# A change to a kernel

A Trainium2 kernel in Tile for eight cores. Each change is traced through the code before it is run; then its result is given, and at the end why.

## The inputs

From the reference program:

~~~python
D_MODEL = 1024
BATCH = 1
SEQ = 256
DEPTH = 1
CHUNK = 64
Q_BLOCK = 128
N_MEM = 256
EPS = 1e-6
A_HEADS = 4
A_QK_DIM = 64
A_V_DIM = 2 * A_QK_DIM
A_WIDTH = A_HEADS * A_V_DIM
REL_BUCKETS = 32
REL_MAX_DIST = 128
POOL_WINDOWS = (2, 4, 8, 16)
POOL_GROUPS = len(POOL_WINDOWS)
POOL_GROUP_DIM = 128
POOL_WIDTH = POOL_GROUPS * POOL_GROUP_DIM
SSD_HEADS = 8
SSD_HEAD_DIM = 64
SSD_WIDTH = SSD_HEADS * SSD_HEAD_DIM
SSD_GROUPS = 2
SSD_STATE = 64
SSD_CONV = 4
SSD_CONV_CH = SSD_WIDTH + 2 * SSD_GROUPS * SSD_STATE
N_BRANCH = 3
COL_Q = 0
COL_K = COL_Q + A_HEADS * 2 * A_QK_DIM
COL_V = COL_K + A_HEADS * 2 * A_QK_DIM
COL_POOL = COL_V + A_WIDTH
COL_Z = COL_POOL + POOL_WIDTH
COL_XBC = COL_Z + SSD_WIDTH
COL_DT = COL_XBC + SSD_CONV_CH
COL_GATE = COL_DT + SSD_HEADS
IN_COLS = COL_GATE + N_BRANCH * D_MODEL
X_HEADS = 4
X_HEAD_DIM = 64
X_WIDTH = X_HEADS * X_HEAD_DIM
N_EGROUPS = 4
EXPERTS_PER_GROUP = 4
N_EXPERTS = N_EGROUPS * EXPERTS_PER_GROUP
EXPERT_TOPK = 2
~~~

The reference program's inputs, by name, type and shape, before any split over the cores:

~~~text
x: bfloat16 [1, 256, 1024]
mem: bfloat16 [1, 256, 1024]
w_in: bfloat16 [1, 1024, 6408]
b_gate: bfloat16 [1, 3072]
lam_q1: bfloat16 [1, 64]
lam_k1: bfloat16 [1, 64]
lam_q2: bfloat16 [1, 64]
lam_k2: bfloat16 [1, 64]
attn_subln_g: bfloat16 [1, 128]
rel_bias_table: bfloat16 [32, 4]
w_pool_group: bfloat16 [1, 4, 128, 128]
pool_scale: bfloat16 [1, 512]
ssd_conv_w: bfloat16 [1, 4, 768]
ssd_conv_b: bfloat16 [1, 768]
ssd_dt_bias: bfloat16 [1, 8]
ssd_A_log: bfloat16 [1, 8]
ssd_D: bfloat16 [1, 8]
ssd_norm_g: bfloat16 [1, 512]
w_branch: bfloat16 [1, 3, 512, 1024]
w_mix_out: bfloat16 [1, 1024, 1024]
g_mix: bfloat16 [1, 1024]
g_xattn: bfloat16 [1, 1024]
g_mem: bfloat16 [1, 1024]
w_xq: bfloat16 [1, 1024, 256]
w_xkv: bfloat16 [1, 1024, 512]
w_xo: bfloat16 [1, 256, 1024]
g_moe: bfloat16 [1, 1024]
w_router_group: bfloat16 [1, 1024, 4]
b_router_group: bfloat16 [1, 4]
w_router_expert: bfloat16 [1, 1024, 16]
b_router_expert: bfloat16 [1, 16]
w_exp_gate: bfloat16 [1, 16, 1024, 512]
w_exp_up: bfloat16 [1, 16, 1024, 512]
w_exp_down: bfloat16 [1, 16, 512, 1024]
g_final: bfloat16 [1024]
~~~

## The kernel

This version passes the check below. Parts that the changes do not touch are left out, as marked.

~~~python
import ml_dtypes
import numpy as np
import concourse.bass as bass
import concourse.tile as tile
from concourse import mybir
BF = mybir.dt.bfloat16
F32 = mybir.dt.float32
ALU = mybir.AluOpType
ACTF = mybir.ActivationFunctionType
ET = mybir.EngineType
AX = mybir.AxisListType
G8 = [list(range(8))]
EPS = 1e-6
COL_Q, COL_K, COL_V, COL_POOL, COL_Z, COL_XBC = 0, 512, 1024, 1536, 2048, 2560
COL_DT, COL_GATE = 3328, 3336
ALLC = ("core_a", "core_b", "hbm")
def input_shard_spec():
    return {
        "w_branch": (None, None, None, ALLC),
        "w_xkv": (None, None, ALLC),
        "ssd_dt_bias": (None, ALLC),
        "ssd_A_log": (None, ALLC),
# ... lines 23 to 31 left out
def _bucket(rel):
    n = abs(rel)
    side = 16 if rel > 0 else 0
    if n < 8:
        return side + n
    for b, lo in ((15, 91), (14, 64), (13, 46), (12, 32), (11, 23), (10, 16), (9, 12), (8, 8)):
        if n >= lo:
            return side + b
# ... lines 40 to 77 left out
    pcf = np.zeros((8, 128, 258), np.float32)
# ... lines 79 to 85 left out
def kernel(tc, ins, outs):
    nc = tc.nc
    out = outs[0]
    C = {k: nc.inline_tensor(v, name="cst_" + k) for k, v in _consts().items()}
    pe, dve, act, pool, sp = nc.tensor, nc.vector, nc.scalar, nc.gpsimd, nc.sync
    with tc.sbuf_pool(name="sb", bufs=1) as sb, tc.psum_pool(name="pp", bufs=8) as pp, tc.tile_pool(
        name="dr", bufs=1, space=bass.MemoryType.DRAM
    ) as dr:
        cur = [sb]
        def T(name, shape, dt=F32, **kw):
            return cur[0].tile(shape, dt, name=name, **kw)
        def Tm(name, shape, dt=F32):
            return sb.tile(shape, dt, name=name)
        early_cm = tc.sbuf_pool(name="early", bufs=1)
        def PS(dt=F32):
            return pp.tile([128, 512 if dt == F32 else 1024], dt, name="ps", tag="ps")
# ... lines 102 to 112 left out
        if True:
            sems = {id(t): s for t, s in zip(shared, cc.sems)}
            def send(dst, src, **kw):
                inc = cc.remote_dma_broadcast_einops(dst[:], src, remote_sem=sems[id(dst)], **kw)
                cc.wait_inc(sems[id(dst)], inc, acquire=[dst[:]])
# ... lines 118 to 139 left out
            gg = pid // 4
            def wslice(name, off, n, tl=None, o=0):
                if tl is None:
                    tl = T(name, [128, 8, n], BF)
                sp.dma_start(
                    out=tl[:, :, o : o + n], in_=w_in[0, :, bass.ds(off, n)].rearrange("(p k) d -> p k d", k=8)
                )
                return tl
            w_A = T("w_A", [128, 8, 128], BF)
            wslice("", COL_XBC + pid * 64, 64, w_A, 0)
            wslice("", COL_XBC + 512 + gg * 64, 64, w_A, 64)
            w_dt = wslice("w_dt", COL_DT + pid, 1)
            sp.dma_start(out=cst[:, 0:384], in_=C["cst"][:, :])
            sp.dma_start(out=gmx[:, 1, :], in_=ins["g_mem"][0].rearrange("(p k) -> p k", k=8))
            sc3 = T("sc3", [128, 3], BF)
            for i, n in enumerate(("ssd_dt_bias", "ssd_A_log", "ssd_D")):
                sp.dma_start(out=sc3[:, i : i + 1], in_=ins[n][0:1, 0:1].broadcast_to([128, 1]))
            w_q = wslice("w_q", COL_Q + hh * 128, 128)
            w_B = T("w_B", [128, 8, 128], BF)
            wslice("", COL_Z + pid * 64, 64, w_B, 0)
            wslice("", COL_XBC + 640 + gg * 64, 64, w_B, 64)
            cwA = T("cwA", [128, 2, 5], BF)
            dve.memset(cwA[0:64, 1, :], 0.0)
            dve.memset(cwA[0:64, 1, 3:4], 1.0)
            cw, cb = ins["ssd_conv_w"], ins["ssd_conv_b"]
            def conv_loads(p0, j, off, eng=pool):
                eng.dma_start(
                    out=cwA[p0 : p0 + 64, j, 0:4], in_=cw[0, :, bass.ds(off, 64)].rearrange("j c -> c j"),
                    allow_slow_non_contiguous=True,
                )
                eng.dma_start(out=cwA[p0 : p0 + 64, j, 4:5], in_=cb[0, bass.ds(off, 64)].unsqueeze(1))
            w_k = wslice("w_k", COL_K + hh * 128, 128)
            lamv = T("lamv", [128, 4, 64], BF)
            for i, n in enumerate(("lam_q1", "lam_k1", "lam_q2", "lam_k2")):
                sp.dma_start(out=lamv[:, i, :], in_=ins[n][0:1, :].broadcast_to([128, 64]))
            w_u = wslice("w_u", COL_POOL + hh * 128, 128)
            wgrp = T("wgrp", [128, 128], BF)
            sp.dma_start(out=wgrp[:], in_=ins["w_pool_group"][0, 0, :, :])
            w_v = wslice("w_v", COL_V + hh * 128, 128)
            pscale = T("pscale", [128, 1], BF)
            sp.dma_start(out=pscale[:], in_=ins["pool_scale"][0].unsqueeze(1))
            subg = T("subg", [128, 1], BF)
# ... lines 182 to 198 left out
            KORD = (0, 2, 4, 6, 1, 3, 5, 7)
            def warm_pe(n):
                ps = PS()
                for i in range(n):
                    pe.matmul(ps[:], lhsT=onesb[:, 0:128], rhs=onesb[:], start=True, stop=True)
            def transT_pe(src):
# ... lines 205 to 215 left out
                return pst
            def transT_hl(pst, hT, gf, ks):
                for k in ks:
                    ps = pst[k // 2][:, (k % 2) * 256 : (k % 2) * 256 + 256]
                    act.activation(out=hT[:, k, 0], in_=ps, func=ACTF.Copy, scale=gf[:, k : k + 1])
                    dve.scalar_tensor_tensor(
                        out=hT[:, k, 1], in0=ps, scalar=gf[:, k : k + 1], in1=hT[:, k, 0], op0=ALU.mult, op1=ALU.subtract,
                    )
            def rms_sq(src, name):
                ss = T(name + "ss", [128, 2])
                for i in range(2):
                    act.activation(out=junk[:], in_=src[:, i], func=ACTF.Square, scale=1.0 / 32, accum_out=ss[:, i : i + 1])
                return ss
            def rms_rs(ss, name):
                rs = T(name + "rs", [128, 2])
                dve.tensor_single_scalar(out=rs[:], in_=ss[:], scalar=EPS, op=ALU.add)
                pool.tensor_tensor(out=rs[:], in0=rs[:], in1=mhalf[:, 0:2], op=ALU.pow)
                return rs
            def row_bcast(rs, name, copy=True):
                diag = T(name + "dg", [128, 2, 128])
                ps = PS()
                for i in range(2):
                    dve.tensor_scalar_mul(out=diag[:, i], in0=ident, scalar1=rs[:, i : i + 1])
                    pe.matmul(ps[:, i * 128 : i * 128 + 128], lhsT=ones[:], rhs=diag[:, i], start=True, stop=True)
                if not copy:
                    return ps[:, 0:256]
                rb = T(name, [128, 256])
                act.copy(out=rb[:], in_=ps[:, 0:256])
                return rb
# ... lines 245 to 301 left out
            def gated(d):
                if last[0] is not None:
                    tc.add_manual_dep(
                        d.ins, last[0].ins.name,
                        mybir.DependencyInfo(mybir.DependencyClass.Sync, mybir.DependencyReason.DATA),
                        reason="dma order",
                    )
                last[0], last[1] = last[1], d
            def dep(d, i):
                tc.add_manual_dep(
                    d.ins, i.ins.name,
                    mybir.DependencyInfo(mybir.DependencyClass.Sync, mybir.DependencyReason.DATA),
                    reason="dma order",
                )
                return d
# ... lines 317 to 327 left out
            def mix_load(k2):
                return sp.dma_start(
                    out=wmix[:, 2 * k2 : 2 * k2 + 2],
                    in_=ins["w_mix_out"][0].rearrange("(k p) d -> p k d", p=128)[:, 2 * k2 : 2 * k2 + 2, :],
                )
            gated(mix_load(0))
            def projT(ps, w):
                i = 0
                for k in KORD:
                    for hl in range(2):
                        pe.matmul(ps, lhsT=w[:, k, :], rhs=hT[:, k, hl, :], start=i == 0, stop=i == 15)
                        i += 1
            ps_A = PS()
            ps_dt = PS()
            n = 0
            for k in KORD:
                for hl in range(2):
                    pe.matmul(ps_A[:, 0:256], lhsT=w_A[:, k, :], rhs=hT[:, k, hl, :], start=n == 0, stop=n == 15)
                    for i in range(2):
                        pe.matmul(ps_dt[:, i : i + 1], lhsT=hT[:, k, hl, i * 128 : i * 128 + 128], rhs=w_dt[:, k, :], start=(n == 0 and i == 0), stop=n == 15, skip_group_check=True)
                    n += 1
            ps_rb = PS()
            for i in range(2):
                pe.matmul(ps_rb[:, i * 128 : i * 128 + 128], lhsT=ones[:], rhs=rbdg[:, i], start=True, stop=True)
            rb = T("rb", [128, 256])
            act.copy(out=rb[:], in_=ps_rb[:, 0:256])
            sc3f = T("sc3f", [128, 3])
            dve.tensor_copy(out=sc3f[:], in_=sc3[:])
            dtx = T("dtx", [128, 2])
            dve.tensor_mul(out=dtx[:], in0=ps_dt[:, 0:2], in1=rs[:])
            dve.tensor_scalar(out=dtx[:], in0=dtx[:], scalar1=sc3f[:, 0:1], scalar2=None, op0=ALU.add)
            dab = T("dab", [128, 2])
            act.activation(out=dab[:], in_=dtx[:], func=ACTF.Abs)
            nA = T("nA", [128, 1])
            act.activation(out=nA[:], in_=sc3f[:, 1:2], func=ACTF.Exp)
            act.activation(out=dab[:], in_=dab[:], func=ACTF.Exp, scale=-1.0)
            act.activation(out=dab[:], in_=dab[:], func=ACTF.Ln, bias=1.0)
            cwf = T("cwf", [128, 2, 5])
            xb = T("xb", [128, 2, 259])
            cv = T("cv", [128, 2, 256])
            dve.memset(xb[:, :, 0:3], 0.0)
            def conv(j, ps):
                dve.tensor_single_scalar(out=cwf[:, j], in_=cwA[:, j], scalar=0.5, op=ALU.mult)
                dve.tensor_mul(out=xb[:, j, 3:259], in0=ps[:, 0:256], in1=rb[:])
                dve.tensor_scalar(out=cv[:, j], in0=xb[:, j, 0:256], scalar1=cwf[:, j, 0:1], scalar2=cwf[:, j, 4:5], op0=ALU.mult, op1=ALU.add)
                for tp in range(1, 4):
                    dve.scalar_tensor_tensor(out=cv[:, j], in0=xb[:, j, tp : tp + 256], scalar=cwf[:, j, tp : tp + 1], in1=cv[:, j], op0=ALU.mult, op1=ALU.add)
            ps_q = PS()
            n = 0
            for k in KORD:
                for hl in range(2):
                    pe.matmul(ps_q[:, 0:128], lhsT=w_q[:, k, :], rhs=hT[:, k, hl, bass.ds(off, 128)], start=n == 0, stop=n == 15)
                    n += 1
            conv(0, ps_A)
            rbq = T("rbq", [128, 128])
            pool.tensor_scalar(out=rbq[:], in0=rb[:, 0:128], scalar1=hsel[:, 0:1], scalar2=None, op0=ALU.mult)
            rbq2 = T("rbq2", [128, 128])
            pool.tensor_scalar(out=rbq2[:], in0=rb[:, 128:256], scalar1=hsel[:, 1:2], scalar2=None, op0=ALU.mult)
            pool.tensor_tensor(out=rbq[:], in0=rbq[:], in1=rbq2[:], op=ALU.add)
            dtc = T("dtc", [128, 2])
            dve.scalar_tensor_tensor(out=dtc[:], in0=dtx[:], scalar=0.0, in1=dab[:], op0=ALU.max, op1=ALU.add)
            ac = T("ac", [128, 2])
            dve.tensor_scalar(out=ac[:], in0=dtc[:], scalar1=nA[:], scalar2=-1.0, op0=ALU.mult, op1=ALU.mult)
            acb = T("acb", [128, 2, 128])
            for i in range(2):
                dve.tensor_scalar_mul(out=acb[:, i], in0=ones[:], scalar1=ac[:, i : i + 1])
            ps_B = PS()
            projT(ps_B[:, 0:256], w_B)
            qT = T("qT", [128, 128])
            dve.tensor_mul(out=qT[:], in0=ps_q[:, 0:128], in1=rbq[:])
            dve.tensor_mul(out=xb[:, 1, 3:259], in0=ps_B[:, 0:256], in1=rb[:])
            pool.tensor_single_scalar(out=cwf[:, 1], in_=cwA[:, 1], scalar=0.5, op=ALU.mult)
            th = T("th", [128, 2, 256])
            sl = T("sl", [128, 2, 256])
            tap = [cv[:, 1]]
            act.activation(out=tap[0], in_=xb[:, 1, 0:256], func=ACTF.Identity, scale=cwf[:, 1, 0:1], bias=cwf[:, 1, 4:5])
            for tp in range(1, 4):
                tap.append((None, th[:, 0], th[:, 1], sl[:, 0])[tp])
                act.activation(out=tap[tp], in_=xb[:, 1, tp : tp + 256], func=ACTF.Copy, scale=cwf[:, 1, tp : tp + 1])
            pool.tensor_tensor(out=tap[0], in0=tap[0], in1=tap[1], op=ALU.add)
            wgf = T("wgf", [128, 128])
            rbu = T("rbu", [128, 144])
            rbu2 = T("rbu2", [128, 144])
            pool.tensor_scalar(out=rbu[:], in0=rb[:, 0:144], scalar1=hsel[:, 0:1], scalar2=8.0, op0=ALU.mult, op1=ALU.mult)
            pool.tensor_scalar(out=rbu2[:], in0=rb[:, 112:256], scalar1=hsel[:, 1:2], scalar2=8.0, op0=ALU.mult, op1=ALU.mult)
            pool.tensor_tensor(out=rbu[:], in0=rbu[:], in1=rbu2[:], op=ALU.add)
            pool.tensor_copy(out=wgf[:], in_=wgrp[:])
            ps_k = PS()
            ps_cs = PS()
            n = 0
            for kk in KORD:
                for hl in range(2):
                    pe.matmul(ps_k[:, 0:256], lhsT=w_k[:, kk, :], rhs=hT[:, kk, hl, :], start=n == 0, stop=n == 15)
                    n += 1
# ... lines 422 to 429 left out
            gps = {}
            def gate_mm(b, k0, k1):
                if k0 == 0:
                    gps[b] = PS()
                for k in range(k0, k1):
                    for hl in range(2):
                        pe.matmul(
                            gps[b][:, 0:256], lhsT=w_g[:, k, b, :], rhs=hT[:, k, hl, :], start=(k == 0 and hl == 0), stop=(k == 7 and hl == 1)
                        )
            def gate_ev(b):
                dve.tensor_mul(out=gt[:, b], in0=gps[b][:, 0:256], in1=rbh[:])
                act.activation(out=gt[:, b], in_=gt[:, b], func=ACTF.Tanh, bias=bgh[:, b : b + 1])
            sE = T("sE", [128, 2, 256])
            for m in range(2):
                ps = PS()
                pe.matmul(ps[:, 0:256], lhsT=qT[64 * m : 64 * m + 64, :], rhs=kT[64 * m : 64 * m + 64, :], start=True, stop=True)
                dve.tensor_tensor(out=sE[:, m], in0=ps[:, 0:256], in1=bm[:], op=ALU.add)
            dve.scalar_tensor_tensor(out=sl[:], in0=th[:], scalar=1.0, in1=cv[:], op0=ALU.add, op1=ALU.mult)
            ps_u = PS()
# ... lines 449 to 462 left out
            dve.tensor_copy(out=sg[:, 128:256], in_=ps_cs[:, 128:256])
            act.activation(out=sg[:, 0:256], in_=sg[:, 0:256], func=ACTF.Exp, bias=ncc[:, 0:1])
            act.activation(out=sg[:, 256:384], in_=sg[:, 256:384], func=ACTF.Exp, bias=ncc[:, 1:2])
            uT = T("uT", [128, 144])
            dve.tensor_mul(out=uT[:], in0=ps_u[:, 0:144], in1=rbu[:])
            lpr = T("lpr", [128, 2, 64])
            lsum = T("lsum", [128, 2])
            nlam = T("nlam", [128, 1])
            lv = lamv[:].rearrange("p (a b) d -> p a b d", b=2)
            dve.tensor_mul(out=lpr[:], in0=lv[:, :, 0, :], in1=lv[:, :, 1, :])
            dve.reduce_sum(out=lsum[:], in_=lpr[:], axis=AX.X)
            lexp = T("lexp", [128, 2])
            ps_v = PS()
            vN = T("vN", [128, 2, 128])
            def v_mm(i):
                n = 0
                for k in KORD:
                    for hl in range(2):
                        pe.matmul(ps_v[:, i * 128 : i * 128 + 128], lhsT=hT[:, k, hl, i * 128 : i * 128 + 128], rhs=w_v[:, k, :], start=(n == 0 and i == 0), stop=n == 15, skip_group_check=True)
                        n += 1
            v_mm(0)
            nmx = T("nmx", [128, 2])
            dve.tensor_reduce(out=nmx[:], in_=sE[:], axis=AX.X, op=ALU.max, negate=True)
            ps_bc = PS()
            pe.matmul(ps_bc[:, 0:256], lhsT=sl[64:128, 0, 0:128], rhs=sl[64:128, 1, :], start=True, stop=True)
            pe.matmul(ps_bc[:, 256:384], lhsT=sl[64:128, 0, 128:256], rhs=sl[64:128, 1, 128:256], start=True, stop=True)
            ps_xs = PS()
            for i in range(2):
                pe.transpose(out=ps_xs[:, i * 64 : i * 64 + 64], in_=sl[0:64, 0, i * 128 : i * 128 + 128], identity=ident[0:64, 0:64])
            xsN = T("xsN", [128, 2, 64])
            act.copy(out=xsN[:], in_=ps_xs[:, 0:128].rearrange("p (i d) -> p i d", i=2))
            ps_uw = PS()
            pe.matmul(ps_uw[:, 0:128], lhsT=uT[:, 0:128], rhs=wgf[:], start=True, stop=True, skip_group_check=True)
            pe.matmul(ps_uw[0:16, 128:256], lhsT=uT[:, 128:144], rhs=wgf[:], start=True, stop=True, skip_group_check=True)
            uw = T("uw", [128, 2, 128])
            act.copy(out=uw[:, 0, :], in_=ps_uw[:, 0:128])
            act.copy(out=uw[0:16, 1, :], in_=ps_uw[0:16, 128:256])
            v_mm(1)
            esum = T("esum", [128, 2])
            act.activation(out=lexp[:], in_=lsum[:], func=ACTF.Exp)
            for m in range(2):
                act.activation(out=sE[:, m], in_=sE[:, m], func=ACTF.Exp, bias=nmx[:, m : m + 1], accum_out=esum[:, m : m + 1])
            M = T("M", [128, 384])
            dve.scalar_tensor_tensor(out=M[:, 0:256], in0=ps_bc[:, 0:256], scalar=dtc[:, 0:1], in1=sg[:, 0:256], op0=ALU.mult, op1=ALU.mult)
            dve.scalar_tensor_tensor(out=M[:, 256:384], in0=ps_bc[:, 256:384], scalar=dtc[:, 1:2], in1=sg[:, 256:384], op0=ALU.mult, op1=ALU.mult)
            dve.scalar_tensor_tensor(
                out=nlam[:], in0=lexp[:, 1:2], scalar=-(0.8 - 0.6), in1=lexp[:, 0:1], op0=ALU.add, op1=ALU.subtract
            )
            er = T("er", [128, 2])
# ... lines 512 to 514 left out
            e1s = T("e1s", [128, 256])
            dve.tensor_scalar_mul(out=e1s[:], in0=sE[:, 1], scalar1=er[:, 1:2])
            dve.scalar_tensor_tensor(out=attn[:], in0=sE[:, 0], scalar=er[:, 0:1], in1=e1s[:], op0=ALU.mult, op1=ALU.add)
            pscf = T("pscf", [128, 1])
            dve.tensor_copy(out=pscf[:], in_=pscale[:])
            ps_b = PS()
            pe.matmul(ps_b[:, 0:128], lhsT=uw[:, 0, :], rhs=pcf[:, 0:128], start=True, stop=False)
            pe.matmul(ps_b[:, 0:128], lhsT=uw[0:16, 1, :], rhs=pcf[0:16, 128:256], start=False, stop=True)
            ps_y = PS()
            pe.matmul(ps_y[0:64, 0:256], lhsT=xsN[:, 0], rhs=M[:, 0:256], start=True, stop=False, skip_group_check=True)
            pe.matmul(ps_y[0:64, 128:256], lhsT=xsN[:, 1], rhs=M[:, 256:384], start=False, stop=True, skip_group_check=True)
            act.mul(out=vN[:, 0, :], in_=ps_v[:, 0:128], mul=rs[:, 0:1])
            act.mul(out=vN[:, 1, :], in_=ps_v[:, 128:256], mul=rs[:, 1:2])
            obhl = T("obhl", [128, 256], BF)
            act.mul(out=obhl[:, 0:128], in_=ps_b[:, 0:128], mul=pscf[:])
            dve.scalar_tensor_tensor(out=obhl[:, 128:256], in0=ps_b[:, 0:128], scalar=pscf[:], in1=obhl[:, 0:128], op0=ALU.mult, op1=ALU.subtract)
            send(r_ob, obhl[:], repeat="R p f -> S p R f")
            yg = T("yg", [64, 256])
            dve.scalar_tensor_tensor(out=yg[:], in0=sl[0:64, 0, :], scalar=sc3f[0:64, 2:3], in1=ps_y[0:64, 0:256], op0=ALU.mult, op1=ALU.add)
            dve.tensor_mul(out=yg[:], in0=yg[:], in1=sl[0:64, 1, :])
            aT = T("aT", [128, 2, 128])
            ps_aT = PS()
# ... lines 537 to 539 left out
            ysq = T("ysq", [64, 256])
            act.activation(out=ysq[:], in_=yg[:], func=ACTF.Square)
            normf = T("normf", [64, 1])
            dve.tensor_copy(out=normf[:], in_=normg[:])
            subf = T("subf", [128, 1])
            dve.tensor_single_scalar(out=subf[:], in_=subg[:], scalar=0.8, op=ALU.mult)
            gate_mm(0, 0, 2)
            ps_o = PS()
            for i in range(2):
                pe.matmul(ps_o[:, 0:128], lhsT=aT[:, i], rhs=vN[:, i, :], start=i == 0, stop=i == 1)
            gate_mm(0, 2, 4)
            ps_s = PS()
            for i in range(2):
                pe.matmul(ps_s[:, i : i + 1], lhsT=ysq[:, i * 128 : i * 128 + 128], rhs=ones[0:64, 0:1], start=True, stop=True, skip_group_check=True)
            ochl = T("ochl", [128, 260], BF)
            act.mul(out=ochl[0:64, 0:256], in_=yg[:], mul=normf[:])
            oss = T("oss", [128, 1])
            ojk = T("ojk", [128, 128])
            act.activation(out=ojk[:], in_=ps_o[:, 0:128], func=ACTF.Square, scale=128 ** -0.5, accum_out=oss[:])
            dve.scalar_tensor_tensor(out=ochl[64:128, 0:256], in0=yg[:], scalar=normf[:], in1=ochl[0:64, 0:256], op0=ALU.mult, op1=ALU.subtract)
            dve.tensor_single_scalar(out=oss[:], in_=oss[:], scalar=EPS, op=ALU.add)
            pool.tensor_tensor(out=oss[:], in0=oss[:], in1=mhalf[:, 0:1], op=ALU.pow)
            dve.tensor_copy(out=ochl[:, 256:258], in_=ps_s[:, 0:2])
            dve.tensor_sub(out=ochl[:, 258:260], in0=ps_s[:, 0:2], in1=ochl[:, 256:258])
            gate_mm(0, 4, 8)
            gate_mm(1, 0, 1)
            on = T("on", [128, 128])
            act.mul(out=on[:], in_=ps_o[:, 0:128], mul=oss[:])
            ps_on = PS()
            pe.transpose(out=ps_on[:, 0:128], in_=on[:], identity=ident)
            oahl = T("oahl", [128, 256], BF)
            act.mul(out=oahl[:, 0:128], in_=ps_on[:, 0:128], mul=subf[:])
            ev = dve.scalar_tensor_tensor(out=oahl[:, 128:256], in0=ps_on[:, 0:128], scalar=subf[:], in1=oahl[:, 0:128], op0=ALU.mult, op1=ALU.subtract)
            send(r_oc, ochl[:], repeat="R p f -> S p R f")
            send(r_oa, oahl[:], repeat="R p f -> S p R f")
            bgh = T("bgh", [128, 3])
            dve.tensor_single_scalar(out=bgh[:], in_=bgate[:], scalar=0.5, op=ALU.mult)
            rbh = T("rbh", [128, 256])
            dve.tensor_single_scalar(out=rbh[:], in_=rb[:], scalar=0.5, op=ALU.mult)
            gate_ev(0)
            mss = T("mss", [128, 2])
            def mem_sq(i):
                act.activation(out=junk[:], in_=memt[:, i], func=ACTF.Square, scale=1.0 / 32, accum_out=mss[:, i : i + 1])
            mem_sq(0)
            gate_mm(1, 1, 4)
            gate_mm(1, 4, 8)
            gate_ev(1)
            mem_sq(1)
            gate_mm(2, 0, 4)
            gate_mm(2, 4, 8)
            rcs = T("rcs", [128, 2])
            rcs4 = T("rcs4", [128, 4])
            rsm = T("rsm", [128, 2])
            dve.reduce_sum(out=rcs4[:], in_=r_oc[:, :, 256:260].rearrange("p r i -> p i r"), axis=AX.X)
            dve.tensor_add(out=rcs[:], in0=rcs4[:, 0:2], in1=rcs4[:, 2:4])
            dve.tensor_scalar(out=rcs[:], in0=rcs[:], scalar1=1.0 / 512, scalar2=EPS, op0=ALU.mult, op1=ALU.add)
            pool.tensor_tensor(out=rcs[:], in0=rcs[:], in1=mhalf[:], op=ALU.pow)
            def diag(src, name):
                dg = T(name, [128, 2, 128])
                for i in range(2):
                    dve.tensor_scalar_mul(out=dg[:, i], in0=ident, scalar1=src[:, i : i + 1])
                return dg
            def diag_mm(dg):
                ps = PS()
                for i in range(2):
                    pe.matmul(ps[:, i * 128 : i * 128 + 128], lhsT=ones[:], rhs=dg[:, i], start=True, stop=True)
                return ps[:, 0:256]
            rcdg = diag(rcs, "rcdg")
            gate_ev(2)
            dve.tensor_single_scalar(out=rsm[:], in_=mss[:], scalar=EPS, op=ALU.add)
            pool.tensor_tensor(out=rsm[:], in0=rsm[:], in1=mhalf[:, 0:2], op=ALU.pow)
            rmdg = diag(rsm, "rmdg")
            wkf = T("wkf", [128, 8, 64])
# ... lines 613 to 630 left out
            def moe_loads(lst, ev):
                last[:] = [None, None]
                for i, (t, n, e, hf) in enumerate(lst):
                    m = t.shape[2] // 2
                    d = sp.dma_start(
                        out=t[:, e, m * hf : m * hf + m],
                        in_=ins[n][0, e].rearrange("(k p) d -> p k d", p=128)[:, m * hf : m * hf + m, :],
                    )
                    gated(d if i else dep(d, ev))
# ... lines 640 to 644 left out
            def br_mm(b, r):
                ps = PS()
                rv = r[:].rearrange("p (h s) (l t) -> p h l s t", s=2, l=2)
                n = 0
                for h in range(4):
                    for hl in range(2):
                        pe.matmul(ps[:, 0:256], lhsT=wbr[:, b, h, :], rhs=rv[:, h, hl], start=n == 0, stop=n == 7)
                        n += 1
                return ps
# ... lines 654 to 671 left out
            def mT_ev(eng, a):
                src = pstm[a][:, 0:512].rearrange("p (b t) -> p b t", b=2)
                (eng.copy if eng is act else eng.tensor_copy)(out=mT[:, 2 * a : 2 * a + 2], in_=src)
# ... lines 675 to 740 left out
        if True:
# ... lines 742 to 745 left out
            def POW(r, src):
                dve.tensor_single_scalar(out=r[:], in_=src, scalar=EPS, op=ALU.add)
                pool.tensor_tensor(out=r[:], in0=r[:], in1=mhalf[:, 0:1], op=ALU.pow)
            def rstd_packed(src, name):
                jk = T(name + "j", [128, 256])
                s1 = T(name + "s", [128, 1])
                act.activation(out=jk[:], in_=src, func=ACTF.Square, accum_out=s1[:])
                ps = PS()
                pe.matmul(ps[:, 0:1], lhsT=bd, rhs=s1[:], start=True, stop=True)
                r = T(name + "r", [128, 1])
                POW(r, ps[:, 0:1])
                return r
# ... lines 758 to 778 left out
            xqp = T("xqp", [128, 256])
            act.copy(out=x1[:], in_=ps_x[:, 0:256])
            act.copy(out=xqp[:], in_=ps_xq[:, 0:256])
            ps_xqT = PS()
            for h in range(4):
                pe.matmul(ps_xqT[0:64, h * 32 : h * 32 + 32], lhsT=xqp[:, 64 * h : 64 * h + 64], rhs=bd[:, 0:32], start=True, stop=True, skip_group_check=True)
            r2 = rstd_packed(x1[:], "n2")
            xqT = T("xqT", [64, 4, 32])
            dve.tensor_copy(out=xqT[:], in_=ps_xqT[0:64, 0:128].rearrange("p (h t) -> p h t", h=4))
            r28 = T("r28", [128, 2])
            dve.tensor_scalar(out=r28[:, 0:1], in0=r2[:], scalar1=128.0, scalar2=None, op0=ALU.mult)
            dve.tensor_scalar(out=r28[:, 1:2], in0=r2[:], scalar1=-128.0, scalar2=None, op0=ALU.mult)
            col1.__exit__(None, None, None)
            r_h0 = T("r_h0", [128, 8, 128], BF)
# ... lines 793 to 804 left out
            def send(dst, src, **kw):
                inc = cc.remote_dma_broadcast_einops(dst[:], src, remote_sem=sems[id(dst)], **kw)
                cc.wait_inc(sems[id(dst)], inc, acquire=[dst[:]])
            ps_sc = PS()
            for h in range(4):
                pe.matmul(ps_sc[32 * h : 32 * h + 32, 0:256], lhsT=xqT[:, h, :], rhs=r_kT[:, h, :], start=True, stop=True, tile_position=(0, 32 * h))
            ps_x2 = PS()
            pe.matmul(ps_x2[:, 0:256], lhsT=ident, rhs=x1[:], start=True, stop=False, skip_group_check=True)
            warm_pe(3)
            xmx = T("xmx", [128, 1])
            dve.tensor_reduce(out=xmx[:], in_=ps_sc[:, 0:256], axis=AX.X, op=ALU.max)
            dve.tensor_mul(out=xmx[:], in0=xmx[:], in1=r28[:, 1:2])
            xe = T("xe", [128, 256])
# ... lines 818 to 930 left out
            tts = []
            def up_mm(w, e, m):
                ps = PS()
                for n, k in enumerate((0, 2, 4, 6, 1, 3, 5, 7)):
                    pe.matmul(
                        ps[:, 0:256], lhsT=w[:, e, k, m * 128 : m * 128 + 128],
                        rhs=hA[k % 2][:, k // 2], start=n == 0, stop=n == 7,
                    )
                return ps
            pend = []
            def fin(t, c):
                at = late.tile([128, 256], BF, name="at", tag="at", bufs=8)
                dve.tensor_mul(out=at[:], in0=t[:], in1=c)
                ats.append(at)
            for e in range(2):
                for m in range(4):
                    psg = up_mm(weg, e, m)
                    if e == 0 and m == 3:
                        ps_cb = PS()
                        for e2 in range(2):
                            pe.matmul(
                                ps_cb[:, e2 * 256 : e2 * 256 + 256], lhsT=pcb[0:16, 256 + e2 * 128 : 384 + e2 * 128],
                                rhs=r_cb[:].rearrange("p r t -> p (r t)"), start=True, stop=True, skip_group_check=True,
                            )
                    psu = up_mm(weu, e, m)
                    uu = late.tile([128, 256], F32, name="uu", tag="uu", bufs=3)
                    dve.tensor_mul(out=uu[:], in0=psg[:, 0:256], in1=rb3)
                    tt = late.tile([128, 256], F32, name="tt", tag="tt", bufs=5)
                    act.activation(out=tt[:], in_=uu[:], func=ACTF.Tanh, scale=0.5)
                    if e == 0 and m == 3:
                        for e2 in range(2):
# ... lines 962 to 991 left out
                def down(d2, ns):
                    d = 2 * b + d2
                    for n in ns:
                        pe.matmul(
                            psy[d2][:, 0:256], lhsT=wed[:, n // 4, n % 4, d * 128 : d * 128 + 128],
                            rhs=ats[n][:], start=n == 0, stop=n == 7,
                        )
# ... lines 999 to 1040 left out
~~~

## The check

Each version is built for the chip and then run in the instruction-level simulator with its race detector on. The run must end, and the outputs must be finite and agree with the reference within bounds. A version can fail by a data race, a semaphore race, a deadlock, NaN or inf, wrong values, a read of memory that it has not written, or a refusal by the build. The simulator fills memory that was never written with NaN and refuses most reads of bytes that still belong to an earlier tile. Tile gives a tile its slot at its first write; tiles of one tag take their slots in the order in which the code first writes them, while other ready work may be reordered; a deadlock over slots is found when the kernel is built.

## Change 1, to the kernel above

~~~diff
--- before.py
+++ after.py
@@ -148,13 +148,14 @@
             w_A = T("w_A", [128, 8, 128], BF)
             wslice("", COL_XBC + pid * 64, 64, w_A, 0)
             wslice("", COL_XBC + 512 + gg * 64, 64, w_A, 64)
-            w_dt = wslice("w_dt", COL_DT + pid, 1)
+            w_vd = T("w_vd", [128, 8, 129], BF)
+            wslice("", COL_V + hh * 128, 128, w_vd, 0)
+            wslice("", COL_DT + pid, 1, w_vd, 128)
             sp.dma_start(out=cst[:, 0:384], in_=C["cst"][:, :])
             sp.dma_start(out=gmx[:, 1, :], in_=ins["g_mem"][0].rearrange("(p k) -> p k", k=8))
             sc3 = T("sc3", [128, 3], BF)
             for i, n in enumerate(("ssd_dt_bias", "ssd_A_log", "ssd_D")):
                 sp.dma_start(out=sc3[:, i : i + 1], in_=ins[n][0:1, 0:1].broadcast_to([128, 1]))
-            w_q = wslice("w_q", COL_Q + hh * 128, 128)
             w_B = T("w_B", [128, 8, 128], BF)
             wslice("", COL_Z + pid * 64, 64, w_B, 0)
             wslice("", COL_XBC + 640 + gg * 64, 64, w_B, 64)
@@ -168,6 +169,7 @@
                     allow_slow_non_contiguous=True,
                 )
                 eng.dma_start(out=cwA[p0 : p0 + 64, j, 4:5], in_=cb[0, bass.ds(off, 64)].unsqueeze(1))
+            w_q = wslice("w_q", COL_Q + hh * 128, 128)
             w_k = wslice("w_k", COL_K + hh * 128, 128)
             lamv = T("lamv", [128, 4, 64], BF)
             for i, n in enumerate(("lam_q1", "lam_k1", "lam_q2", "lam_k2")):
@@ -175,7 +177,6 @@
             w_u = wslice("w_u", COL_POOL + hh * 128, 128)
             wgrp = T("wgrp", [128, 128], BF)
             sp.dma_start(out=wgrp[:], in_=ins["w_pool_group"][0, 0, :, :])
-            w_v = wslice("w_v", COL_V + hh * 128, 128)
             pscale = T("pscale", [128, 1], BF)
             sp.dma_start(out=pscale[:], in_=ins["pool_scale"][0].unsqueeze(1))
             subg = T("subg", [128, 1], BF)
@@ -338,39 +339,54 @@
                         pe.matmul(ps, lhsT=w[:, k, :], rhs=hT[:, k, hl, :], start=i == 0, stop=i == 15)
                         i += 1
             ps_A = PS()
-            ps_dt = PS()
-            n = 0
-            for k in KORD:
-                for hl in range(2):
-                    pe.matmul(ps_A[:, 0:256], lhsT=w_A[:, k, :], rhs=hT[:, k, hl, :], start=n == 0, stop=n == 15)
+            ps_v = PS()
+            ps_rb = PS()
+            def v_mm(i, n):
+                k, hl = KORD[n // 2], n % 2
+                pe.matmul(
+                    ps_v[:, i * 129 : i * 129 + 129], lhsT=hT[:, k, hl, i * 128 : i * 128 + 128], rhs=w_vd[:, k, :],
+                    start=(n == 0 and i == 0), stop=n == 15, skip_group_check=True,
+                )
+            for n in range(16):
+                k, hl = KORD[n // 2], n % 2
+                pe.matmul(ps_A[:, 0:256], lhsT=w_A[:, k, :], rhs=hT[:, k, hl, :], start=n == 0, stop=n == 15)
+                if n >= 3:
+                    v_mm(0, n - 3)
+                if n == 12:
                     for i in range(2):
-                        pe.matmul(ps_dt[:, i : i + 1], lhsT=hT[:, k, hl, i * 128 : i * 128 + 128], rhs=w_dt[:, k, :], start=(n == 0 and i == 0), stop=n == 15, skip_group_check=True)
-                    n += 1
-            ps_rb = PS()
-            for i in range(2):
-                pe.matmul(ps_rb[:, i * 128 : i * 128 + 128], lhsT=ones[:], rhs=rbdg[:, i], start=True, stop=True)
+                        pe.matmul(ps_rb[:, i * 128 : i * 128 + 128], lhsT=ones[:], rhs=rbdg[:, i], start=True, stop=True)
             rb = T("rb", [128, 256])
             act.copy(out=rb[:], in_=ps_rb[:, 0:256])
+            for n in range(13, 16):
+                v_mm(0, n)
+            for n in range(16):
+                v_mm(1, n)
+            ps_B = PS()
+            projT(ps_B[:, 0:256], w_B)
             sc3f = T("sc3f", [128, 3])
             dve.tensor_copy(out=sc3f[:], in_=sc3[:])
-            dtx = T("dtx", [128, 2])
-            dve.tensor_mul(out=dtx[:], in0=ps_dt[:, 0:2], in1=rs[:])
-            dve.tensor_scalar(out=dtx[:], in0=dtx[:], scalar1=sc3f[:, 0:1], scalar2=None, op0=ALU.add)
-            dab = T("dab", [128, 2])
-            act.activation(out=dab[:], in_=dtx[:], func=ACTF.Abs)
             nA = T("nA", [128, 1])
             act.activation(out=nA[:], in_=sc3f[:, 1:2], func=ACTF.Exp)
-            act.activation(out=dab[:], in_=dab[:], func=ACTF.Exp, scale=-1.0)
-            act.activation(out=dab[:], in_=dab[:], func=ACTF.Ln, bias=1.0)
             cwf = T("cwf", [128, 2, 5])
             xb = T("xb", [128, 2, 259])
             cv = T("cv", [128, 2, 256])
             dve.memset(xb[:, :, 0:3], 0.0)
+            dtx = T("dtx", [128, 2])
+            dab = T("dab", [128, 2])
+            vN = T("vN", [128, 2, 128])
+            dve.tensor_single_scalar(out=cwf[:, 0], in_=cwA[:, 0], scalar=0.5, op=ALU.mult)
             def conv(j, ps):
-                dve.tensor_single_scalar(out=cwf[:, j], in_=cwA[:, j], scalar=0.5, op=ALU.mult)
                 dve.tensor_mul(out=xb[:, j, 3:259], in0=ps[:, 0:256], in1=rb[:])
                 dve.tensor_scalar(out=cv[:, j], in0=xb[:, j, 0:256], scalar1=cwf[:, j, 0:1], scalar2=cwf[:, j, 4:5], op0=ALU.mult, op1=ALU.add)
                 for tp in range(1, 4):
+                    if tp == 2:
+                        for i in range(2):
+                            dve.tensor_scalar(out=dtx[:, i : i + 1], in0=ps_v[:, i * 129 + 128 : i * 129 + 129], scalar1=rs[:, i : i + 1], scalar2=sc3f[:, 0:1], op0=ALU.mult, op1=ALU.add)
+                        act.activation(out=dab[:], in_=dtx[:], func=ACTF.Abs)
+                        act.activation(out=dab[:], in_=dab[:], func=ACTF.Exp, scale=-1.0)
+                        act.activation(out=dab[:], in_=dab[:], func=ACTF.Ln, bias=1.0)
+                        for i in range(2):
+                            act.mul(out=vN[:, i, :], in_=ps_v[:, i * 129 : i * 129 + 128], mul=rs[:, i : i + 1])
                     dve.scalar_tensor_tensor(out=cv[:, j], in0=xb[:, j, tp : tp + 256], scalar=cwf[:, j, tp : tp + 1], in1=cv[:, j], op0=ALU.mult, op1=ALU.add)
             ps_q = PS()
             n = 0
@@ -384,6 +400,7 @@
             rbq2 = T("rbq2", [128, 128])
             pool.tensor_scalar(out=rbq2[:], in0=rb[:, 128:256], scalar1=hsel[:, 1:2], scalar2=None, op0=ALU.mult)
             pool.tensor_tensor(out=rbq[:], in0=rbq[:], in1=rbq2[:], op=ALU.add)
+            dve.tensor_mul(out=xb[:, 1, 3:259], in0=ps_B[:, 0:256], in1=rb[:])
             dtc = T("dtc", [128, 2])
             dve.scalar_tensor_tensor(out=dtc[:], in0=dtx[:], scalar=0.0, in1=dab[:], op0=ALU.max, op1=ALU.add)
             ac = T("ac", [128, 2])
@@ -391,11 +408,15 @@
             acb = T("acb", [128, 2, 128])
             for i in range(2):
                 dve.tensor_scalar_mul(out=acb[:, i], in0=ones[:], scalar1=ac[:, i : i + 1])
-            ps_B = PS()
-            projT(ps_B[:, 0:256], w_B)
+            lpr = T("lpr", [128, 2, 64])
+            lsum = T("lsum", [128, 2])
+            nlam = T("nlam", [128, 1])
+            lv = lamv[:].rearrange("p (a b) d -> p a b d", b=2)
+            dve.tensor_mul(out=lpr[:], in0=lv[:, :, 0, :], in1=lv[:, :, 1, :])
+            dve.reduce_sum(out=lsum[:], in_=lpr[:], axis=AX.X)
+            lexp = T("lexp", [128, 2])
             qT = T("qT", [128, 128])
             dve.tensor_mul(out=qT[:], in0=ps_q[:, 0:128], in1=rbq[:])
-            dve.tensor_mul(out=xb[:, 1, 3:259], in0=ps_B[:, 0:256], in1=rb[:])
             pool.tensor_single_scalar(out=cwf[:, 1], in_=cwA[:, 1], scalar=0.5, op=ALU.mult)
             th = T("th", [128, 2, 256])
             sl = T("sl", [128, 2, 256])
@@ -405,13 +426,13 @@
                 tap.append((None, th[:, 0], th[:, 1], sl[:, 0])[tp])
                 act.activation(out=tap[tp], in_=xb[:, 1, tp : tp + 256], func=ACTF.Copy, scale=cwf[:, 1, tp : tp + 1])
             pool.tensor_tensor(out=tap[0], in0=tap[0], in1=tap[1], op=ALU.add)
-            wgf = T("wgf", [128, 128])
             rbu = T("rbu", [128, 144])
             rbu2 = T("rbu2", [128, 144])
             pool.tensor_scalar(out=rbu[:], in0=rb[:, 0:144], scalar1=hsel[:, 0:1], scalar2=8.0, op0=ALU.mult, op1=ALU.mult)
             pool.tensor_scalar(out=rbu2[:], in0=rb[:, 112:256], scalar1=hsel[:, 1:2], scalar2=8.0, op0=ALU.mult, op1=ALU.mult)
             pool.tensor_tensor(out=rbu[:], in0=rbu[:], in1=rbu2[:], op=ALU.add)
-            pool.tensor_copy(out=wgf[:], in_=wgrp[:])
+            rbh = T("rbh", [128, 256])
+            pool.tensor_scalar(out=rbh[:], in0=rb[:], scalar1=0.5, scalar2=None, op0=ALU.mult)
             ps_k = PS()
             ps_cs = PS()
             n = 0
@@ -436,8 +457,10 @@
                         pe.matmul(
                             gps[b][:, 0:256], lhsT=w_g[:, k, b, :], rhs=hT[:, k, hl, :], start=(k == 0 and hl == 0), stop=(k == 7 and hl == 1)
                         )
-            def gate_ev(b):
+            bgh = T("bgh", [128, 3])
+            def gate_ev1(b):
                 dve.tensor_mul(out=gt[:, b], in0=gps[b][:, 0:256], in1=rbh[:])
+            def gate_ev2(b):
                 act.activation(out=gt[:, b], in_=gt[:, b], func=ACTF.Tanh, bias=bgh[:, b : b + 1])
             sE = T("sE", [128, 2, 256])
             for m in range(2):
@@ -463,45 +486,34 @@
             dve.tensor_copy(out=sg[:, 128:256], in_=ps_cs[:, 128:256])
             act.activation(out=sg[:, 0:256], in_=sg[:, 0:256], func=ACTF.Exp, bias=ncc[:, 0:1])
             act.activation(out=sg[:, 256:384], in_=sg[:, 256:384], func=ACTF.Exp, bias=ncc[:, 1:2])
+            nmx = T("nmx", [128, 2])
+            dve.tensor_reduce(out=nmx[:], in_=sE[:], axis=AX.X, op=ALU.max, negate=True)
             uT = T("uT", [128, 144])
             dve.tensor_mul(out=uT[:], in0=ps_u[:, 0:144], in1=rbu[:])
-            lpr = T("lpr", [128, 2, 64])
-            lsum = T("lsum", [128, 2])
-            nlam = T("nlam", [128, 1])
-            lv = lamv[:].rearrange("p (a b) d -> p a b d", b=2)
-            dve.tensor_mul(out=lpr[:], in0=lv[:, :, 0, :], in1=lv[:, :, 1, :])
-            dve.reduce_sum(out=lsum[:], in_=lpr[:], axis=AX.X)
-            lexp = T("lexp", [128, 2])
-            ps_v = PS()
-            vN = T("vN", [128, 2, 128])
-            def v_mm(i):
-                n = 0
-                for k in KORD:
-                    for hl in range(2):
-                        pe.matmul(ps_v[:, i * 128 : i * 128 + 128], lhsT=hT[:, k, hl, i * 128 : i * 128 + 128], rhs=w_v[:, k, :], start=(n == 0 and i == 0), stop=n == 15, skip_group_check=True)
-                        n += 1
-            v_mm(0)
-            nmx = T("nmx", [128, 2])
-            dve.tensor_reduce(out=nmx[:], in_=sE[:], axis=AX.X, op=ALU.max, negate=True)
             ps_bc = PS()
             pe.matmul(ps_bc[:, 0:256], lhsT=sl[64:128, 0, 0:128], rhs=sl[64:128, 1, :], start=True, stop=True)
             pe.matmul(ps_bc[:, 256:384], lhsT=sl[64:128, 0, 128:256], rhs=sl[64:128, 1, 128:256], start=True, stop=True)
-            ps_xs = PS()
             for i in range(2):
-                pe.transpose(out=ps_xs[:, i * 64 : i * 64 + 64], in_=sl[0:64, 0, i * 128 : i * 128 + 128], identity=ident[0:64, 0:64])
+                pe.transpose(out=ps_bc[:, 384 + i * 64 : 448 + i * 64], in_=sl[0:64, 0, i * 128 : i * 128 + 128], identity=ident[0:64, 0:64])
             xsN = T("xsN", [128, 2, 64])
-            act.copy(out=xsN[:], in_=ps_xs[:, 0:128].rearrange("p (i d) -> p i d", i=2))
-            ps_uw = PS()
-            pe.matmul(ps_uw[:, 0:128], lhsT=uT[:, 0:128], rhs=wgf[:], start=True, stop=True, skip_group_check=True)
-            pe.matmul(ps_uw[0:16, 128:256], lhsT=uT[:, 128:144], rhs=wgf[:], start=True, stop=True, skip_group_check=True)
-            uw = T("uw", [128, 2, 128])
-            act.copy(out=uw[:, 0, :], in_=ps_uw[:, 0:128])
-            act.copy(out=uw[0:16, 1, :], in_=ps_uw[0:16, 128:256])
-            v_mm(1)
+            act.copy(out=xsN[:], in_=ps_bc[:, 384:512].rearrange("p (i d) -> p i d", i=2))
             esum = T("esum", [128, 2])
             act.activation(out=lexp[:], in_=lsum[:], func=ACTF.Exp)
             for m in range(2):
                 act.activation(out=sE[:, m], in_=sE[:, m], func=ACTF.Exp, bias=nmx[:, m : m + 1], accum_out=esum[:, m : m + 1])
+            uTl = T("uTl", [128, 2, 144], BF)
+            act.copy(out=uTl[:, 0], in_=uT[:])
+            gate_mm(0, 0, 4)
+            ps_uw = PS()
+            for hl in range(2):
+                pe.matmul(ps_uw[:, 0:128], lhsT=uTl[:, hl, 0:128], rhs=wgrp[:], start=hl == 0, stop=hl == 1, skip_group_check=True)
+            for hl in range(2):
+                pe.matmul(ps_uw[0:16, 128:256], lhsT=uTl[:, hl, 128:144], rhs=wgrp[:], start=False, stop=hl == 1, skip_group_check=True)
+            uw = T("uw", [128, 2, 128])
+            act.copy(out=uw[:, 0, :], in_=ps_uw[:, 0:128])
+            act.copy(out=uw[0:16, 1, :], in_=ps_uw[0:16, 128:256])
+            gate_mm(0, 4, 6)
+            dve.tensor_sub(out=uTl[:, 1], in0=uT[:], in1=uTl[:, 0])
             M = T("M", [128, 384])
             dve.scalar_tensor_tensor(out=M[:, 0:256], in0=ps_bc[:, 0:256], scalar=dtc[:, 0:1], in1=sg[:, 0:256], op0=ALU.mult, op1=ALU.mult)
             dve.scalar_tensor_tensor(out=M[:, 256:384], in0=ps_bc[:, 256:384], scalar=dtc[:, 1:2], in1=sg[:, 256:384], op0=ALU.mult, op1=ALU.mult)
@@ -517,17 +529,16 @@
             dve.scalar_tensor_tensor(out=attn[:], in0=sE[:, 0], scalar=er[:, 0:1], in1=e1s[:], op0=ALU.mult, op1=ALU.add)
             pscf = T("pscf", [128, 1])
             dve.tensor_copy(out=pscf[:], in_=pscale[:])
-            ps_b = PS()
-            pe.matmul(ps_b[:, 0:128], lhsT=uw[:, 0, :], rhs=pcf[:, 0:128], start=True, stop=False)
-            pe.matmul(ps_b[:, 0:128], lhsT=uw[0:16, 1, :], rhs=pcf[0:16, 128:256], start=False, stop=True)
             ps_y = PS()
             pe.matmul(ps_y[0:64, 0:256], lhsT=xsN[:, 0], rhs=M[:, 0:256], start=True, stop=False, skip_group_check=True)
             pe.matmul(ps_y[0:64, 128:256], lhsT=xsN[:, 1], rhs=M[:, 256:384], start=False, stop=True, skip_group_check=True)
-            act.mul(out=vN[:, 0, :], in_=ps_v[:, 0:128], mul=rs[:, 0:1])
-            act.mul(out=vN[:, 1, :], in_=ps_v[:, 128:256], mul=rs[:, 1:2])
+            ps_b = ps_uw[:, 256:384]
+            pe.matmul(ps_b, lhsT=uw[:, 0, :], rhs=pcf[:, 0:128], start=False, stop=False, skip_group_check=True)
+            pe.matmul(ps_b, lhsT=uw[0:16, 1, :], rhs=pcf[0:16, 128:256], start=False, stop=True, skip_group_check=True)
+            gate_mm(0, 6, 8)
             obhl = T("obhl", [128, 256], BF)
-            act.mul(out=obhl[:, 0:128], in_=ps_b[:, 0:128], mul=pscf[:])
-            dve.scalar_tensor_tensor(out=obhl[:, 128:256], in0=ps_b[:, 0:128], scalar=pscf[:], in1=obhl[:, 0:128], op0=ALU.mult, op1=ALU.subtract)
+            act.mul(out=obhl[:, 0:128], in_=ps_b, mul=pscf[:])
+            dve.scalar_tensor_tensor(out=obhl[:, 128:256], in0=ps_b, scalar=pscf[:], in1=obhl[:, 0:128], op0=ALU.mult, op1=ALU.subtract)
             send(r_ob, obhl[:], repeat="R p f -> S p R f")
             yg = T("yg", [64, 256])
             dve.scalar_tensor_tensor(out=yg[:], in0=sl[0:64, 0, :], scalar=sc3f[0:64, 2:3], in1=ps_y[0:64, 0:256], op0=ALU.mult, op1=ALU.add)
@@ -543,11 +554,11 @@
             dve.tensor_copy(out=normf[:], in_=normg[:])
             subf = T("subf", [128, 1])
             dve.tensor_single_scalar(out=subf[:], in_=subg[:], scalar=0.8, op=ALU.mult)
-            gate_mm(0, 0, 2)
+            gate_mm(1, 0, 2)
             ps_o = PS()
             for i in range(2):
                 pe.matmul(ps_o[:, 0:128], lhsT=aT[:, i], rhs=vN[:, i, :], start=i == 0, stop=i == 1)
-            gate_mm(0, 2, 4)
+            gate_mm(1, 2, 4)
             ps_s = PS()
             for i in range(2):
                 pe.matmul(ps_s[:, i : i + 1], lhsT=ysq[:, i * 128 : i * 128 + 128], rhs=ones[0:64, 0:1], start=True, stop=True, skip_group_check=True)
@@ -561,8 +572,10 @@
             pool.tensor_tensor(out=oss[:], in0=oss[:], in1=mhalf[:, 0:1], op=ALU.pow)
             dve.tensor_copy(out=ochl[:, 256:258], in_=ps_s[:, 0:2])
             dve.tensor_sub(out=ochl[:, 258:260], in0=ps_s[:, 0:2], in1=ochl[:, 256:258])
-            gate_mm(0, 4, 8)
-            gate_mm(1, 0, 1)
+            gate_mm(1, 4, 8)
+            gate_mm(2, 0, 1)
+            dve.tensor_single_scalar(out=bgh[:], in_=bgate[:], scalar=0.5, op=ALU.mult)
+            gate_ev1(0)
             on = T("on", [128, 128])
             act.mul(out=on[:], in_=ps_o[:, 0:128], mul=oss[:])
             ps_on = PS()
@@ -572,21 +585,15 @@
             ev = dve.scalar_tensor_tensor(out=oahl[:, 128:256], in0=ps_on[:, 0:128], scalar=subf[:], in1=oahl[:, 0:128], op0=ALU.mult, op1=ALU.subtract)
             send(r_oc, ochl[:], repeat="R p f -> S p R f")
             send(r_oa, oahl[:], repeat="R p f -> S p R f")
-            bgh = T("bgh", [128, 3])
-            dve.tensor_single_scalar(out=bgh[:], in_=bgate[:], scalar=0.5, op=ALU.mult)
-            rbh = T("rbh", [128, 256])
-            dve.tensor_single_scalar(out=rbh[:], in_=rb[:], scalar=0.5, op=ALU.mult)
-            gate_ev(0)
+            gate_ev2(0)
+            gate_ev1(1)
             mss = T("mss", [128, 2])
             def mem_sq(i):
                 act.activation(out=junk[:], in_=memt[:, i], func=ACTF.Square, scale=1.0 / 32, accum_out=mss[:, i : i + 1])
             mem_sq(0)
-            gate_mm(1, 1, 4)
-            gate_mm(1, 4, 8)
-            gate_ev(1)
+            gate_ev2(1)
             mem_sq(1)
-            gate_mm(2, 0, 4)
-            gate_mm(2, 4, 8)
+            gate_mm(2, 1, 8)
             rcs = T("rcs", [128, 2])
             rcs4 = T("rcs4", [128, 4])
             rsm = T("rsm", [128, 2])
@@ -605,7 +612,8 @@
                     pe.matmul(ps[:, i * 128 : i * 128 + 128], lhsT=ones[:], rhs=dg[:, i], start=True, stop=True)
                 return ps[:, 0:256]
             rcdg = diag(rcs, "rcdg")
-            gate_ev(2)
+            gate_ev1(2)
+            gate_ev2(2)
             dve.tensor_single_scalar(out=rsm[:], in_=mss[:], scalar=EPS, op=ALU.add)
             pool.tensor_tensor(out=rsm[:], in0=rsm[:], in1=mhalf[:, 0:2], op=ALU.pow)
             rmdg = diag(rsm, "rmdg")
@@ -782,9 +790,9 @@
             ps_xqT = PS()
             for h in range(4):
                 pe.matmul(ps_xqT[0:64, h * 32 : h * 32 + 32], lhsT=xqp[:, 64 * h : 64 * h + 64], rhs=bd[:, 0:32], start=True, stop=True, skip_group_check=True)
-            r2 = rstd_packed(x1[:], "n2")
             xqT = T("xqT", [64, 4, 32])
             dve.tensor_copy(out=xqT[:], in_=ps_xqT[0:64, 0:128].rearrange("p (h t) -> p h t", h=4))
+            r2 = rstd_packed(x1[:], "n2")
             r28 = T("r28", [128, 2])
             dve.tensor_scalar(out=r28[:, 0:1], in0=r2[:], scalar1=128.0, scalar2=None, op0=ALU.mult)
             dve.tensor_scalar(out=r28[:, 1:2], in0=r2[:], scalar1=-128.0, scalar2=None, op0=ALU.mult)
@@ -810,7 +818,7 @@
                 pe.matmul(ps_sc[32 * h : 32 * h + 32, 0:256], lhsT=xqT[:, h, :], rhs=r_kT[:, h, :], start=True, stop=True, tile_position=(0, 32 * h))
             ps_x2 = PS()
             pe.matmul(ps_x2[:, 0:256], lhsT=ident, rhs=x1[:], start=True, stop=False, skip_group_check=True)
-            warm_pe(3)
+            warm_pe(2)
             xmx = T("xmx", [128, 1])
             dve.tensor_reduce(out=xmx[:], in_=ps_sc[:, 0:256], axis=AX.X, op=ALU.max)
             dve.tensor_mul(out=xmx[:], in0=xmx[:], in1=r28[:, 1:2])
@@ -945,6 +953,7 @@
             for e in range(2):
                 for m in range(4):
                     psg = up_mm(weg, e, m)
+                    psu = up_mm(weu, e, m)
                     if e == 0 and m == 3:
                         ps_cb = PS()
                         for e2 in range(2):
@@ -952,7 +961,6 @@
                                 ps_cb[:, e2 * 256 : e2 * 256 + 256], lhsT=pcb[0:16, 256 + e2 * 128 : 384 + e2 * 128],
                                 rhs=r_cb[:].rearrange("p r t -> p (r t)"), start=True, stop=True, skip_group_check=True,
                             )
-                    psu = up_mm(weu, e, m)
                     uu = late.tile([128, 256], F32, name="uu", tag="uu", bufs=3)
                     dve.tensor_mul(out=uu[:], in0=psg[:, 0:256], in1=rb3)
                     tt = late.tile([128, 256], F32, name="tt", tag="tt", bufs=5)
~~~

### Trace

1. The hunks in order.
 - Loads: `w_dt` and `w_v` merge into `w_vd` [128, 8, 129]; the `w_q` load moves down.
 - Projections: `ps_dt` goes, `ps_v` gets 258 columns, `v_mm(i, n)` does one matmul and is interleaved with `ps_A`; `ps_rb` and `ps_B` move up; `dtx`, `dab` and `vN` are formed inside `conv` at `tp == 2`.
 - `xb[:, 1]`, `lpr`, `lsum`, `nlam` and `lexp` move up.
 - `wgf` goes; `rbh` moves to Pool.
 - `gate_ev` splits into `gate_ev1` and `gate_ev2`; `bgh` is declared earlier.
 - `nmx` moves up; `ps_xs` folds into `ps_bc[:, 384:512]`; `uTl` [128, 2, 144] bf16 is new, and `ps_uw` comes from two passes over it.
 - `ps_b` becomes `ps_uw[:, 256:384]`.
 - The `gate_mm` pieces are redistributed, and `bgh` and `gate_ev1(0)` are placed before `on`.
 - Late: `r2` after `xqT`, `warm_pe(2)`, and `psu` before `ps_cb`.

2. Does `w_vd` hold what `v_mm` reads? `wslice("", COL_V + hh * 128, 128, w_vd, 0)` writes columns 0..127, and `wslice("", COL_DT + pid, 1, w_vd, 128)` writes column 128. The operand `w_vd[:, k, :]` is 129 columns, all written. `hT` is [.., 128] as lhsT, so the output is 128 partitions by 129 columns.

3. Do the two halves of `ps_v` share a bank safely? Half 0 is columns 0..128, half 1 is 129..257: 258 fp32, 1032 bytes of 2048. Only i=0, n=0 has `start` true. Trips of the loop: n=0 issues `ps_A` only; n=3 issues `v_mm(0, 0)`; n=12 issues `v_mm(0, 9)` and the two `ps_rb` matmuls; n=15 issues `v_mm(0, 12)`. Then 13..15 follow, and after them `v_mm(1, 0..15)`. That is 16 terms per half. The first term of half 1 meets clear bits on its columns and overwrites, as the Trainium skill's PSUM page describes for one `first_mm` per bank and disjoint columns. `ps_A` and `ps_rb` are other tiles, so other banks.

4. Is `dtx` equal to the old value? It was ps·rs + bias; it is now `scalar1=rs[:, i : i + 1]`, mult, then add `sc3f[:, 0:1]`, per column. The source column i*129+128 is 128 and 257, the dt column of each half. `sc3f` is written before `conv(0, ps_A)`. The printed code calls `conv` once, so `dab` and `vN` are built once; `dtc` comes after that call. `vN` takes columns 0..127 and 129..256. Closed.

5. Does `cwf[:, 0]` have its writer? The multiply moved in front of `def conv`, with `cwA` as source as before. `cwf[:, 1]` is still written by Pool before the activations. `rbh` from `pool.tensor_scalar` has SBUF operands only and is written before the first `gate_ev1`.

6. `ps_bc` now holds 256 + 128 + 128 = 512 columns, exactly one bank. Matmuls with `start=True` at 0 and 256 and two fp32 transposes at 384 and 448 are each complete alone. Starting one clears bits, not data, and nothing accumulates later. `xsN` reads 384:512, both transposes. `M` reads 0:384. Closed.

7. Who writes `uTl` before its first read? In code order:
 - `act.copy(out=uTl[:, 0], in_=uT[:])` writes half 0 only.
 - `gate_mm(0, 0, 4)` does not touch it.
 - `for hl in range(2): pe.matmul(ps_uw[:, 0:128], lhsT=uTl[:, hl, 0:128], ...)`: hl=0 reads `uTl[:, 0, 0:128]`, written; hl=1 reads `uTl[:, 1, 0:128]`.
 - The second loop reads `uTl[:, 0, 128:144]` and then `uTl[:, 1, 128:144]`.
 - The two `act.copy` into `uw` follow, then `gate_mm(0, 4, 6)`.
 - Only then comes `dve.tensor_sub(out=uTl[:, 1], in0=uT[:], in1=uTl[:, 0])`.
 `uTl` is a tile created by this hunk, and no other printed line writes half 1.

8. Could the dependency tracking put the subtraction first? Dependencies come from the order in which the code records accesses. At the hl=1 matmul no write of `uTl[:, 1]` is recorded, so no read-after-write edge exists. When the subtraction is recorded, the earlier reads make it a write-after-read, which holds it behind the matmuls. So the reordering of ready work cannot rescue it: the read comes first on every schedule.

9. What does the read return? The tile has its slot, given by the first write to half 0, but the 144 bf16 elements per partition of half 1 (288 bytes) are unwritten by this tile. They are either never-written bytes, which the simulator fills with NaN, or bytes of an earlier tile. Either is a read of memory that this tile never wrote. If it were let through with NaN, `ps_uw`, `uw`, `ps_b` and `obhl` would all be NaN.

10. Are the start flags of `ps_uw` sound apart from this? The first matmul clears the bank over all four quadrants. Columns 128:256 on partitions 0..15 then meet clear bits and overwrite, and the second term adds. Columns 256:384 for `ps_b` do the same with `start=False`. No later start touches that bank before `obhl` is read. Closed.

11. Gate pieces: `gate_mm(0, ...)` covers 0-4, 4-6, 6-8; `gate_mm(1, ...)` 0-2, 2-4, 4-8; `gate_mm(2, ...)` 0-1, 1-8. Each covers k = 0..7 once. `gate_ev1(0)` follows the last piece of b=0, and `bgh` is written before `gate_ev2(0)`.

12. PSUM slots: when `gps[2]` is first written, `gps[0]`, `gps[1]`, `ps_o` and `ps_s` may still be in use, plus perhaps `ps_aT` and `ps_uw`, below 8. Apart from that of `gps[1]`, their readers do not wait for `gps[2]`. At `ps_uw` the live ones are about `ps_bc` and `gps[0]`. No cycle shows.

13. The late hunks: `xqT` before `r2` swaps independent work; `warm_pe(2)` drops one dummy matmul; `psu` is now written before `ps_cb`, and each still has its own later reader. Nothing is lost.

14. Weighing: the certain fault is step 7, met at the hl=1 matmul into `ps_uw`, before anything else could go wrong. The forecast is a read of unwritten memory; the alternative label is the NaN that it would bring, should the simulator report the value instead of the read.

Verdict before the run: it reads memory that it has not written, or goes out of bounds (chance of passing: 3 in 100).

### Result

The version failed with a data race.

~~~text
concourse.bass_interp.WorkerRaceCondition: Worker process crashed during simulation: 1 (exit code 1), 2 (exit code 1), 3 (exit code 1), 4 (exit code 1), 5 (exit code 1), 6 (exit code 1), 7 (exit code 1), 8 (exit code 1)
Worker 1 raised bass_rust.PsumBankConflict: PSUM bank conflict (core 0): PE WRITE(ps_521) and the earlier PE WRITE(ps_521) both use PSUM bank 2, partitions 0-31, and nothing orders them: the earlier instruction is PE instruction #340 and engine PE is only synchronized with PE instructions through #304. PSUM collision: two Tensor Engine matmuls from different row tiles (stationary operands at SBUF partitions 64 and 0, tiling mode 64x128) write the same PSUM bank quadrant (partitions 0-127 and 0-127) without ordering. The PE array runs different row tiles of one tiling mode concurrently; on trn2 [cut]
Prior Instruction I-523 :  PE Matmult out=[dt.float32@ps_521_set+256:[[512, 128], [1, 128]]] in=[dt.float32@sl_442_set+33152:[[512, 64], [1, 128]], dt.float32@sl_442_set+32896:[[512, 64], [1, 128]]] start_tensor_calc=True stop_tensor_calc=True tile_size=(64, 128) tile_position=(64, 0)  layer=timed_kernel
Current Instruction I-524 :  PE Matmult out=[dt.float32@ps_521_set+384:[[512, 128], [1, 64]]] in=[dt.float32@cst_118_set:[[512, 64], [1, 64]], dt.float32@sl_442_set:[[512, 64], [1, 128]]] start_tensor_calc=True stop_tensor_calc=True is_transpose=True tile_size=(64, 128) tile_position=(0, 0)  layer=timed_kernel
Prior Instruction Traceback:
File "kernel.py", line 495, in kernel
pe.matmul(ps_bc[:, 256:384], lhsT=sl[64:128, 0, 128:256], rhs=sl[64:128, 1, 128:256], start=True, stop=True)
Current Instruction Traceback:
File "kernel.py", lin
~~~

## Trying a fix

The message (cut in the tiling explanation and the second traceback) puts prior I-523, PE instruction #340, at `ps_521` columns 256:384, with row tile (64, 0) from `sl[64:128]`. I-524 is the transpose from `sl[0:64]`, row tile (0, 0), at column 384 of the same bank. PE is synchronized only through #304, and queue order does not separate row tiles. Step 6 checked columns and bits, not row tiles; the fold of `ps_xs` into `ps_bc` set it off. A repair must separate the banks, so the transposes get their own `PS()` back, without a forced wait. No other printed bank mixes row tiles 0 and 64. Step 7's fault is still there and unreached: `dve.tensor_sub` must write `uTl[:, 1]` before the hl=1 matmuls, so it moves up.

~~~diff
--- before.py
+++ after.py
@@ -494,8 +494,9 @@
             pe.matmul(ps_bc[:, 0:256], lhsT=sl[64:128, 0, 0:128], rhs=sl[64:128, 1, :], start=True, stop=True)
             pe.matmul(ps_bc[:, 256:384], lhsT=sl[64:128, 0, 128:256], rhs=sl[64:128, 1, 128:256], start=True, stop=True)
+            ps_xs = PS()
             for i in range(2):
-                pe.transpose(out=ps_bc[:, 384 + i * 64 : 448 + i * 64], in_=sl[0:64, 0, i * 128 : i * 128 + 128], identity=ident[0:64, 0:64])
+                pe.transpose(out=ps_xs[:, i * 64 : i * 64 + 64], in_=sl[0:64, 0, i * 128 : i * 128 + 128], identity=ident[0:64, 0:64])
             xsN = T("xsN", [128, 2, 64])
-            act.copy(out=xsN[:], in_=ps_bc[:, 384:512].rearrange("p (i d) -> p i d", i=2))
+            act.copy(out=xsN[:], in_=ps_xs[:, 0:128].rearrange("p (i d) -> p i d", i=2))
             esum = T("esum", [128, 2])
             act.activation(out=lexp[:], in_=lsum[:], func=ACTF.Exp)
@@ -504,4 +505,5 @@
             uTl = T("uTl", [128, 2, 144], BF)
             act.copy(out=uTl[:, 0], in_=uT[:])
+            dve.tensor_sub(out=uTl[:, 1], in0=uT[:], in1=uTl[:, 0])
             gate_mm(0, 0, 4)
             ps_uw = PS()
@@ -514,5 +516,4 @@
             act.copy(out=uw[0:16, 1, :], in_=ps_uw[0:16, 128:256])
             gate_mm(0, 4, 6)
-            dve.tensor_sub(out=uTl[:, 1], in0=uT[:], in1=uTl[:, 0])
             M = T("M", [128, 384])
             dve.scalar_tensor_tensor(out=M[:, 0:256], in0=ps_bc[:, 0:256], scalar=dtc[:, 0:1], in1=sg[:, 0:256], op0=ALU.mult, op1=ALU.mult)
~~~

Live PSUM tiles never share a bank, so the row tiles 64 and 0 no longer meet, and both halves of `uTl` are written before any matmul reads them. The new risk is one more of the 8 PSUM slots. `xsN` frees `ps_xs` without waiting for later TensorE work, so a slot cycle is unlikely, though left-out lines hide some tiles. SBUF use is unchanged. Another fault behind the first remains possible in the moved gate and projection work. Chance of passing: 83 in 100.

The patched version passed the check.

The run confirms that the patched version passes; it was not run on a chip. Both repairs went in together, so neither is proven alone. The separate `ps_xs` cures the race, and the moved `dve.tensor_sub` puts the write before the reads. It gives up the fold of the transposes into `ps_bc`, hence one more PSUM slot. "A repair must separate the banks" is too strong: a real completion wait between the two writes would do as well.

## Why change 1 failed

The deciding rule is in the message and in the Trainium skill's PSUM page: two TensorE writes from different row tiles of one tiling mode into one bank and quadrant collide unless something stronger than queue order separates them. Disjoint columns do not help. Before the change, the separate `ps_xs` protected these lines.

The second fault has its own rule: a read recorded before the write gets no edge from it, so the write must stand first in the code.

The hazard exists on the chip too: for two such writes from different row tiles of one tiling mode, that page records error 1004 at 4 or more fp32 columns per matmul, and these write 128 and 64. This pair itself was not run on a chip.

The trace in hindsight. Step 6 went wrong. It counted 512 columns, saw that nothing accumulates, and wrote "Closed." It assumed that TensorE writes to one bank need only disjoint columns and sound flags, and never compared start partitions, which the printed lines show.

Steps 7 to 9 found a second fault that stands in the code. The race was reported first, and its transposes precede the `uTl` matmuls in the code, so that read was not shown by any run. The patched version lacks the fault: `dve.tensor_sub` writes `uTl[:, 1]` before the matmuls. Step 9 was right that this would be a read of unwritten bytes, but step 14 erred in saying it is met "before anything else could go wrong".

To carry over. When a change packs several TensorE outputs into one PSUM tile, compare the start partitions of their stationary operands wherever the contraction is shorter than 128 rows: different row tiles of one tiling mode on the same bank and quadrant need a real ordering or separate PSUM tiles, whatever their columns.
